# A change to a kernel

A Trainium2 kernel in Tile for eight cores. Each change is traced through the code before it is run; then its result is given, and at the end why.

## The inputs

From the reference program:

~~~python
D_MODEL = 1024
BATCH = 1
SEQ = 1024
DEPTH = 1
D_MIX = 2 * D_MODEL
D_SSM = D_MIX // 2
SSM_HEAD_DIM = 64
SSM_HEADS = D_SSM // SSM_HEAD_DIM
SSM_GROUPS = 2
SSM_HEADS_PER_GROUP = SSM_HEADS // SSM_GROUPS
D_STATE = 128
D_CONV = 5
CHUNK = 128
D_XBC = D_SSM + 2 * SSM_GROUPS * D_STATE
D_ATTN = D_MIX - D_SSM
ATTN_HEADS = 8
ATTN_HEAD_DIM = D_ATTN // ATTN_HEADS // 2
ATTN_V_DIM = 2 * ATTN_HEAD_DIM
Q_BLOCK = 128
D_IN_PROJ = D_SSM + D_XBC + 2 * SSM_HEADS + 4 * D_ATTN
ALPHA = (2.0 * DEPTH) ** 0.25
BETA = (8.0 * DEPTH) ** -0.25
LN_EPS = 1e-5
RMS_EPS = 1e-5
kernel_name = "hybrid_ssd_diffattn_deepnorm_encoder"
_first_inputs = setup_float32
_narrow_inputs = setup_float32
~~~

## The kernel

This version passes the check below.

~~~python
import numpy as np
import ml_dtypes
import concourse.bass as bass
from concourse import mybir
from concourse.libnrt import PhysicalAddress, get_dma_mask_from_physical, logical_to_physical_core_id
AF = mybir.ActivationFunctionType
ALU = mybir.AluOpType
AX = mybir.AxisListType
BF = mybir.dt.bfloat16
F32 = mybir.dt.float32
ALLC = ("core_a", "core_b", "hbm")
GROUPS = [list(range(8))]
ALPHA = 2.0 ** 0.25
EPS = 1e-5
LAM_INIT = 0.8 - 0.6
GUARD = 3600.0
def input_shard_spec():
    return {
        "x": (None, ALLC, None),
        "A_log_fwd": (None, ALLC),
        "A_log_bwd": (None, ALLC),
        "dt_bias_fwd": (None, ALLC),
        "dt_bias_bwd": (None, ALLC),
        "D_skip": (None, ALLC),
    }
def _const_tables():
    pos = np.arange(1024)
    blk, off = pos // 128, pos % 128
    qrow = np.zeros((64, 1024), np.float32)
    for i in range(8):
        ind = (blk == i).astype(np.float32)
        qrow[i] = ind
        qrow[8 + i] = ind
        qrow[16 + i] = ind * off
    krow = np.zeros((8, 64, 1024), np.float32)
    dtile = np.zeros((8, 128, 256), np.float32)
    ar = np.arange(128)
    for h in range(8):
        slope = 2.0 ** -(h + 1)
        for i in range(8):
            s = np.sign(i - blk).astype(np.float32)
            krow[h, i] = -slope * s * 128 * (i - blk)
            krow[h, 8 + i] = slope * s * off
            krow[h, 16 + i] = -slope * s
        krow[h, 32:40] = 1.0
        dtile[h, :, 0:128] = -slope * np.abs(ar[:, None] - ar[None, :])
        dtile[h, :, 128:256] = np.exp(dtile[h, :, 0:128])
    up = (ar[:, None] <= ar[None, :]).astype(np.float32)
    lo = (ar[:, None] >= ar[None, :]).astype(np.float32)
    misc = np.concatenate([np.eye(128, dtype=np.float32), ((ar[:, None] % 32) == np.arange(8)[None, :]).astype(np.float32)], axis=1)
    b = ml_dtypes.bfloat16
    return qrow.astype(b), krow.astype(b), dtile.astype(b), misc.astype(b), np.concatenate([np.eye(128, dtype=np.float32), up, lo, np.ones((128, 128), np.float32)], axis=1)
def kernel(tc, ins, outs):
    nc = tc.nc
    out = outs[0]
    qrow_n, krow_n, dtile_n, misc_n, miscf_n = _const_tables()
    qrow_d = nc.inline_tensor(qrow_n, name="c_qrow")
    krow_d = nc.inline_tensor(krow_n, name="c_krow")
    dtile_d = nc.inline_tensor(dtile_n, name="c_dtile")
    misc_d = nc.inline_tensor(misc_n, name="c_misc")
    miscf_d = nc.inline_tensor(miscf_n, name="c_miscf")
    scr = nc.dram_tensor("scr_rows", [32, 128], F32)
    x, w_in, w_out = ins["x"], ins["w_in"], ins["w_out"]
    pid = nc.sync.partition_id()
    grp = pid // 4
    vpid = nc.vector.partition_id()
    import contextlib
    with contextlib.ExitStack() as st:
        pool = st.enter_context(tc.sbuf_pool(name="sb", bufs=1))
        wk = st.enter_context(tc.sbuf_pool(name="wk", bufs=2))
        pa = st.enter_context(tc.psum_pool(name="pa", bufs=2))
        pb = st.enter_context(tc.psum_pool(name="pb", bufs=4))
        st.enter_context(nc.allow_non_contiguous_dma(reason="column slices"))
        st.enter_context(nc.allow_low_precision(reason="bf16 kernel"))
        SHARE = {"tbc": "ga4", "res1": "g4a", "res2": "wxs", "res3": "ga5", "res0": "xt", "xac": "pT0", "M": "woB",  "xt": "xt", "E": "g8b", "sq2": "pT1", "us": "g2", "R0": "ga4", "R1": "ga5","R2":"ga6","R3":"ga7", "fin0": "hT0", "fin1": "hT1", "fin2": "hT2", "fin3": "hT3", "zt": "pT0", "hw": "g4a", "H0": "g4a", "H1": "wxs", "wbb": "g2c", "wcc": "g4b", "wqk": "g4c", "xe": "g4b", "usq": "g4c",
                 "bca": "g8", "rows": "g8", "dg": "g4d", "cbm": "g4d", "wtm": "g6", "yt": "g6", "cbr": "g4d", "xp": "g2", "u": "g2", "uT": "g2c", "xsT": "g2c", "yT": "g2c"}
        def T(name, shape, dt=BF):
            return pool.tile(shape, dt, name=name, tag=SHARE.get(name, name))
        def PA(dt=F32):
            return pa.tile([128, 1024], dt, name="psa", tag="A")
        def PB(shape, dt=F32):
            return pb.tile(shape, dt, name="psb", tag="B")
        ms = tc.manual_schedule()
        st.enter_context(ms)
        zt = T("zt", [128, 512])
        nc.vector.memset(zt[:], 0.0)
        epsc = T("epsc", [128, 1], F32)
        nc.vector.memset(epsc[:], EPS)
        dmy = T("dmy", [1, 8])
        nc.vector.memset(dmy[:, bass.ds(vpid, 1)], 0.0)
        hTs = [T("hT%d" % q, [128, 10, 2, 128]) for q in range(4)]
        hTr = [T("hTr%d" % q, [128, 2, 128]) for q in range(4)]
        for q in range(4):
            nc.gpsimd.memset(hTs[q][:, 0, :, 126:128], 0.0)
            nc.gpsimd.memset(hTs[q][:, 9, :, 0:2], 0.0)
        dts = T("dts", [128, 8, 4], F32)
        dtr = T("dtr", [128, 8, 4], F32)
        NCH = 4
        ch = [hTs[s][:, 1:9, :, :].rearrange("p r k t -> p r (k t)") for s in range(NCH)]
        cmh = tc.collective(replica_groups=GROUPS, shared_outs=list(ch) + [dtr[:]], sems=NCH + 1)
        cch = cmh.__enter__()
        nc.scalar.preload_act_table_set("natural_log_exp_and_others")
        xt = T("xt", [128, 1024])
        nc.sync.dma_start(out=xt[:, 0:512], in_=x[0, :, 0:512])
        nc.scalar.dma_start(out=xt[:, 512:1024], in_=x[0, :, 512:1024])
        cmisc = T("cmisc", [128, 136])
        nc.sync.dma_start(out=cmisc[:], in_=misc_d[:, :])
        smr = T("smr", [64, 128])
        nc.scalar.dma_start(out=smr[0:8, :], in_=ins["ln_emb_g"][:].rearrange("(k p) -> k p", p=128))
        nc.scalar.dma_start(out=smr[8:16, :], in_=ins["ln_emb_b"][:].rearrange("(k p) -> k p", p=128))
        ident, bmask = cmisc[:, 0:128], cmisc[:, 128:136]
        smc = T("smc", [32, 128])
        def wslice(col, n=128):
            return w_in[0, :, bass.ds(col, n)].rearrange("(k p) c -> p k c", p=128)
        wdt = T("wdt", [128, 8, 32])
        nc.scalar.dma_start(out=wdt[:], in_=w_in[0, :, 2560:2592].rearrange("(k p) c -> p k c", p=128))
        par = T("par", [128, 10])
        smb = T("smb", [1, 2, 128])
        wxs = T("wxs", [128, 8, 128])
        nc.sync.dma_start(out=wxs[:], in_=wslice(1024 + 128 * pid))
        wbb = T("wbb", [128, 8, 128])
        wcc = T("wcc", [128, 8, 128])
        nc.sync.dma_start(out=wbb[:], in_=wslice(2048 + 128 * grp))
        for j in range(2):
            nc.sync.dma_start(out=smc[5 + 5 * j:10 + 5 * j, :], in_=ins["conv_w"][0, :, bass.ds(1024 + 256 * j + 128 * grp, 128)])
        nc.sync.dma_start(out=smc[0:5, :], in_=ins["conv_w"][0, :, bass.ds(128 * pid, 128)])
        smx = T("smx", [1, 128])
        nc.sync.dma_start(out=smx[:], in_=ins["conv_b"][0:1, bass.ds(128 * pid, 128)])
        nc.sync.dma_start(out=smb[:], in_=ins["conv_b"][0:1, bass.ds(1024 + 128 * grp, 384)].rearrange("a (j c) -> a j c", c=128)[:, 0:3:2, :])
        neghalf = T("neghalf", [128, 8], F32)
        nc.gpsimd.memset(neghalf[:], -0.5)
        hrow = T("hrow", [1, 256])
        nc.gpsimd.memset(hrow[:], 0.5)
        va = T("va", [128, 8, 130])
        nc.gpsimd.memset(va[:, :, 128:130], 1.0)
        oq = T("oq", [128, 4])
        nc.gpsimd.memset(oq[:], 0.0)
        nc.gpsimd.memset(oq[:, 0:1], 1.0)
        nc.gpsimd.memset(oq[:, 3:4], 1.0)
        mx32 = T("mx32", [32, 32], F32)
        nc.gpsimd.memset(mx32[:], 0.0)
        xp = T("xp", [128, 1028])
        nc.gpsimd.memset(xp[:, 0:2], 0.0)
        nc.gpsimd.memset(xp[:, 1026:1028], 0.0)
        def rsqrt(dst, src, n, scale):
            tmp = wk.tile([128, n], F32, name="rs_t%d" % n)
            nc.vector.tensor_scalar(tmp[:], src, scale, EPS, op0=ALU.mult, op1=ALU.add)
            nc.gpsimd.tensor_tensor(dst, tmp[:], neghalf[:, 0:n], op=ALU.pow)
        def arsqrt(dst, src, scale):
            nc.scalar.activation(dst, src, AF.Ln, bias=epsc[:], scale=scale)
            nc.scalar.activation(dst, dst, AF.Exp, scale=-0.5)
        st1 = T("st1", [128, 2, 6], F32)
        mv1 = T("mv1", [128, 2], F32)
        rs1 = T("rs1", [128, 1], F32)
        for i in range(2):
            nc.vector.bn_stats(st1[:, i, :], xt[:, i * 512:(i + 1) * 512])
        nc.vector.bn_aggr(mv1[:], st1[:].rearrange("p a b -> p (a b)"))
        arsqrt(rs1[:], mv1[:, 1:2], 1.0)
        xn = T("xn", [128, 1024])
        pwm = PA()
        for i in range(10):
            nc.tensor.matmul(pwm[:, 0:512], lhsT=zt[:, 0:128], rhs=zt[:], start=True, stop=True)
        pgb = PA(BF)
        nc.tensor.transpose(pgb[:, 0:16], smr[0:16, :], ident[0:16, 0:16])
        gb = T("gb", [128, 16], F32)
        nc.scalar.copy(gb[:], pgb[:, 0:16])
        ptx = [PB([128, 256], BF) for q in range(4)]
        def ptk(k):
            return ptx[2 * (k // 4) + k % 2][:, (k % 4) // 2 * 128:(k % 4) // 2 * 128 + 128]
        for s in range(2):
            nc.vector.tensor_scalar(xn[:, s * 512:(s + 1) * 512], xt[:, s * 512:(s + 1) * 512], mv1[:, 0:1], rs1[:], op0=ALU.subtract, op1=ALU.mult)
        for k in range(8):
            nc.tensor.transpose(ptk(k), xn[:, k * 128:(k + 1) * 128], ident)
        for i in range(5):
            nc.tensor.matmul(pwm[:, 0:512], lhsT=zt[:, 0:128], rhs=zt[:], start=True, stop=True)
        for k in (0, 2, 4, 6):
            nc.vector.tensor_scalar(hTr[k // 2][:, k % 2, :], ptk(k), gb[:, k:k + 1], gb[:, 8 + k:9 + k], op0=ALU.mult, op1=ALU.add)
        for k in (1, 3, 5, 7):
            nc.scalar.activation(hTr[k // 2][:, k % 2, :], ptk(k), AF.Identity, bias=gb[:, 8 + k:9 + k], scale=gb[:, k:k + 1])
        for j, n in ((2, "dt_bias_fwd"), (3, "dt_bias_bwd"), (0, "A_log_fwd"), (1, "A_log_bwd"), (4, "D_skip")):
            nc.scalar.dma_start(out=par[:, 2 * j:2 * j + 2], in_=ins[n][0:1, :].to_broadcast([128, 2]))
        for s in range(NCH):
            n = cch.remote_dma_broadcast_einops(ch[s], hTr[s][:].rearrange("p k t -> p (k t)"), remote_sem=cch.sems[s], repeat="R p f -> S p R f")
            cch.wait_inc(cch.sems[s], n, acquire=[ch[s]])
        psd = PB([128, 32])
        for k in range(8):
            nc.tensor.matmul(psd[:], lhsT=hTr[k // 2][:, k % 2, :], rhs=wdt[:, k, :], start=(k == 0), stop=(k == 7))
        nc.vector.tensor_copy(dts[:].rearrange("p c (d h) -> p d c h", d=2), psd[:].rearrange("p (d c h) -> p d c h", d=2, c=8))
        n = cch.remote_dma_broadcast_einops(dtr[:], dts[:], remote_sem=cch.sems[NCH], rearrange="R p S f -> S p R f")
        cch.wait_inc(cch.sems[NCH], n, acquire=[dtr[:]])
        cmh.__exit__(None, None, None)
        for i in range(5):
            nc.tensor.matmul(pwm[:, 0:512], lhsT=zt[:, 0:128], rhs=zt[:], start=True, stop=True)
        psm = PB([128, 64], BF)
        nc.tensor.transpose(psm[:, 0:15], smc[0:15, :], ident[0:15, 0:15])
        cwh = T("cwh", [128, 16], F32)
        nc.scalar.mul(cwh[:, 0:15], psm[:, 0:15], 0.5)
        wqk = T("wqk", [128, 8, 256])
        wtm = T("wtm", [128, 8, 384])
        nc.gpsimd.tensor_copy(wcc[0:1, 0, 0:1], hTs[0][0:1, 1, 0, 0:1])
        dg = T("dg", [128, 3, 5, 128])
        for j in (1, 2):
            for k in range(5):
                nc.gpsimd.tensor_scalar(dg[:, j, k, :], ident, cwh[:, 5 * j + k:5 * j + k + 1], 1.0, op0=ALU.mult, op1=ALU.mult)
        nc.sync.dma_start(out=wcc[:], in_=wslice(2304 + 128 * grp))
        nc.sync.dma_start(out=wqk[:, :, 0:128], in_=wslice(2592 + 128 * pid))
        nc.sync.dma_start(out=wqk[:, :, 128:256], in_=wslice(3616 + 128 * pid))
        cmf = T("cmf", [128, 512], F32)
        nc.sync.dma_start(out=cmf[:], in_=miscf_d[:, :])
        identf, upf, lof, onesf = (cmf[:, i * 128:(i + 1) * 128] for i in range(4))
        nc.sync.dma_start(out=wtm[:, :, 0:128], in_=wslice(5664 + 128 * pid))
        nc.sync.dma_start(out=wtm[:, :, 128:256], in_=wslice(0 + 128 * pid))
        nc.sync.dma_start(out=wtm[:, :, 256:384], in_=wslice(4640 + 128 * pid))
        qa = [T("qa0", [128, 1024]), T("qa1", [128, 1024])]
        ka = [T("ka0", [128, 1024]), T("ka1", [128, 1024])]
        nc.sync.dma_start(out=qa[0][64:128, :], in_=qrow_d[:, :])
        nc.sync.dma_start(out=qa[1][0:64, :], in_=qrow_d[:, :])
        kr = krow_d[bass.ds(pid, 1), :, :].rearrange("a p c -> (a p) c")
        nc.sync.dma_start(out=ka[0][64:128, :], in_=kr)
        nc.sync.dma_start(out=ka[1][0:64, :], in_=kr)
        dtile = T("dtile", [128, 256])
        nc.sync.dma_start(out=dtile[:], in_=dtile_d[bass.ds(pid, 1), :, :].rearrange("a p c -> (a p) c"))
        def hrhs(k, half):
            return hTs[k // 2][:, 1 + 4 * half:5 + 4 * half, k % 2, :]
        w4 = vpid % 4
        hw = T("hw", [128, 8, 260])
        psx = PA()
        psbc = [PB([128, 260]) for j in range(2)]
        for s in range(4):
            ks = slice(2 * s, 2 * s + 2)
            for a in range(2):
                nc.vector.tensor_copy(hw[:, ks, 2 + a * 128:130 + a * 128], hTs[s][:, bass.ds(2 * w4 + 1 + a, 1), :, :].rearrange("p r k t -> p (r k) t"))
            nc.vector.tensor_copy(hw[:, ks, 0:2], hTs[s][:, bass.ds(2 * w4, 1), :, 126:128].rearrange("p r k t -> p (r k) t"))
            nc.vector.tensor_copy(hw[:, ks, 258:260], hTs[s][:, bass.ds(2 * w4 + 3, 1), :, 0:2].rearrange("p r k t -> p (r k) t"))
            for half in range(2):
                for k in range(2 * s, 2 * s + 2):
                    nc.tensor.matmul(psx[:, half * 512:(half + 1) * 512], lhsT=wxs[:, k, :], rhs=hrhs(k, half), start=(k == 0), stop=(k == 7))
            for k in range(2 * s, 2 * s + 2):
                nc.tensor.matmul(psbc[0][:], lhsT=wbb[:, k, :], rhs=hw[:, k, :], start=(k == 0), stop=(k == 7))
        psmx = PB([128, 2], BF)
        nc.tensor.transpose(psmx[:, 0:1], smx[:], ident[0:1, 0:1])
        nc.scalar.mul(cwh[:, 15:16], psmx[:, 0:1], 0.5)
        nc.scalar.copy(xp[:, 2:514], psx[:, 0:512])
        nc.scalar.copy(xp[:, 514:1026], psx[:, 512:1024])
        bcp = T("bcp", [128, 2, 260])
        bco = T("bco", [128, 2, 256])
        bca = T("bca", [128, 8, 512])
        bcT = T("bcT", [128, 4, 2, 256])
        vgrp = vpid // 4
        def BT(c):
            return bcT[:, c // 2, 0, (c % 2) * 128:(c % 2) * 128 + 128]
        def CT(c):
            return bcT[:, c // 2, 1, (c % 2) * 128:(c % 2) * 128 + 128]
        xtm = T("xtm", [128, 8, 128])
        btm = T("btm", [128, 8, 128])
        xsT = T("xsT", [128, 1024])
        pbc = {}
        def bconv(j):
            ps = PB([128, 256])
            for k in range(5):
                nc.tensor.matmul(ps[:], lhsT=dg[:, 1 + j, k, :], rhs=bcp[:, j, k:k + 256], start=(k == 0), stop=False)
            nc.tensor.matmul(ps[:], lhsT=smb[0:1, j, :], rhs=hrow[:], start=False, stop=True)
            pbc[j] = ps
        tbc = T("tbc", [128, 2, 256], F32)
        def bsilu(j):
            nc.scalar.activation(tbc[:, j, :], pbc[j][:], AF.Tanh)
            nc.vector.scalar_tensor_tensor(bco[:, j, :], in0=tbc[:, j, :], scalar=1.0, in1=pbc[j][:], op0=ALU.add, op1=ALU.mult)
        xac = T("xac", [128, 2, 1024], F32)
        def xconv(k):
            if k == 0:
                nc.vector.tensor_scalar(xac[:, 0, :], xp[:, 0:1024], cwh[:, 0:1], cwh[:, 15:16], op0=ALU.mult, op1=ALU.add)
            else:
                nc.vector.scalar_tensor_tensor(xac[:, 0, :], in0=xp[:, k:k + 1024], scalar=cwh[:, k:k + 1], in1=xac[:, 0, :], op0=ALU.mult, op1=ALU.add)
        def proj_half(ps, j, half, k0=0, k1=8):
            for k in range(k0, k1):
                nc.tensor.matmul(ps[:, 0:512], lhsT=wqk[:, k, j * 128:(j + 1) * 128], rhs=hrhs(k, half), start=(k == 0), stop=(k == 7))
        nc.vector.tensor_copy(bcp[:, 0, :], psbc[0][:])
        pfil = PB([128, 512])
        def filler(n):
            for i in range(n):
                nc.tensor.matmul(pfil[:], lhsT=wxs[:, 0, :], rhs=hrhs(0, 0), start=True, stop=True)
        filler(2)
        aneg = T("aneg", [128, 4], F32)
        parf = T("parf", [128, 2], F32)
        nc.scalar.activation(aneg[:], par[:, 0:4], AF.Exp)
        dtx = T("dtx", [128, 4, 8], F32)
        nc.vector.tensor_tensor(dtx[:], dtr[:].rearrange("p t j -> p j t"), par[:, 4:8].unsqueeze(2).to_broadcast([128, 4, 8]), op=ALU.add)
        dta_ = T("dtabs", [128, 32], F32)
        dtxf = dtx[:].rearrange("p a b -> p (a b)")
        nc.vector.scalar_tensor_tensor(dta_[:], in0=dtxf, scalar=-1.0, in1=dtxf, op0=ALU.mult, op1=ALU.max)
        nc.scalar.activation(dta_[:], dta_[:], AF.Exp, scale=-1.0)
        nc.scalar.activation(dta_[:], dta_[:], AF.Ln, bias=1.0)
        xconv(0)
        nc.vector.tensor_scalar(aneg[:], aneg[:], -1.0, None, op0=ALU.mult)
        dt = T("dt", [128, 4, 8], F32)
        dtf = dt[:].rearrange("p a b -> p (a b)")
        nc.vector.scalar_tensor_tensor(dtf, in0=dtxf, scalar=0.0, in1=dta_[:], op0=ALU.max, op1=ALU.add)
        dtA = T("dtA", [128, 4, 8], F32)
        nc.vector.tensor_tensor(dtA[:], dt[:], aneg[:].unsqueeze(2).to_broadcast([128, 4, 8]), op=ALU.mult)
        dtAf = dtA[:].rearrange("p a b -> p (a b)")
        lnd = T("lnd", [128, 32], F32)
        nc.vector.tensor_copy(parf[:], par[:, 8:10])
        nc.vector.tensor_scalar(lnd[:], dtf, 1e-30, None, op0=ALU.max)
        nc.scalar.activation(lnd[:], lnd[:], AF.Ln)
        nc.scalar.preload_act_table_set("exp_and_others")
        bconv(0)
        filler(1)
        for k in range(8):
            nc.tensor.matmul(psbc[1][:], lhsT=wcc[:, k, :], rhs=hw[:, k, :], start=(k == 0), stop=(k == 7))
        nc.vector.tensor_copy(bcp[:, 1, :], psbc[1][:])
        bsilu(0)
        sq2 = T("sq2", [128, 2, 1024])
        sqq, sqk = sq2[:, 0, :], sq2[:, 1, :]
        psq = [PA()]
        proj_half(psq[0], 0, 0)
        def qev(half, what):
            hs = slice(512 * half, 512 * half + 512)
            p_ = psq[half][:, 0:512]
            if what == 0:
                nc.scalar.mul(qa[0][0:64, hs], p_[0:64, :], 0.125)
            elif what == 1:
                nc.scalar.mul(qa[1][64:128, hs], p_[64:128, :], 0.125)
            else:
                nc.scalar.activation(sqq[:, hs], p_, AF.Square, scale=0.125)
        def kev(half, what):
            hs = slice(512 * half, 512 * half + 512)
            p_ = psk[half][:, 0:512]
            if what == 0:
                nc.scalar.activation(sqk[:, hs], p_, AF.Square)
            elif what == 1:
                nc.scalar.copy(ka[1][64:128, hs], p_[64:128, :])
            else:
                nc.scalar.copy(ka[0][0:64, hs], p_[0:64, :])
        qev(0, 0)
        qev(0, 1)
        xconv(1)
        ps = PB([128, 64])
        nc.tensor.matmul(ps[:, 0:16], lhsT=upf, rhs=dtAf[:, 0:16], start=True, stop=True)
        nc.tensor.matmul(ps[:, 16:32], lhsT=lof, rhs=dtAf[:, 16:32], start=True, stop=True)
        nc.tensor.matmul(ps[:, 32:64], lhsT=onesf, rhs=dtAf, start=True, stop=True)
        cs = T("cs", [128, 64], F32)
        nc.vector.tensor_copy(cs[:], ps[:])
        bconv(1)
        bsilu(1)
        qev(0, 2)
        with tc.collective(replica_groups=GROUPS, shared_outs=[bca[:]], sems=1) as cc:
            (r,) = cc.sems
            n = cc.remote_dma_broadcast_einops(bca[:], bco[:].rearrange("p a b -> p (a b)"), remote_sem=r, repeat="R p f -> S p R f")
            cc.wait_inc(r, n, acquire=[bca[:]])
        xconv(2)
        psq.append(PA())
        proj_half(psq[1], 0, 1, 0, 4)
        csT = PB([32, 128])
        nc.tensor.transpose(csT[:], cs[:, 0:32], identf)
        proj_half(psq[1], 0, 1, 4, 8)
        psk = [PA()]
        proj_half(psk[0], 1, 0)
        csr = T("csr", [32, 128], F32)
        nc.vector.tensor_copy(csr[:], csT[:])
        nc.sync.dma_start(out=scr[:, :], in_=csr[:])
        al = T("al", [128, 32], F32)
        nal = T("nal", [128, 32], F32)
        nc.vector.tensor_tensor(al[:], cs[:, 0:32], lnd[:], op=ALU.subtract)
        tmp32 = T("tmp32", [128, 32], F32)
        nc.vector.tensor_tensor(tmp32[:], cs[:, 32:64], al[:], op=ALU.subtract)
        ee = T("ee", [128, 96], F32)
        for w in range(3):
            qev(1, w)
        nc.scalar.activation(ee[:, 64:96], tmp32[:], AF.Exp)
        nc.scalar.activation(ee[:, 0:64], cs[:], AF.Exp)
        ee3 = ee[:].rearrange("p (a c) -> p a c", c=8)
        nc.vector.tensor_scalar(nal[:], al[:], -1.0, None, op0=ALU.mult)
        xconv(3)
        xconv(4)
        kev(0, 0)
        kev(0, 1)
        nc.scalar.activation(xac[:, 1, :], xac[:, 0, :], AF.Tanh)
        kev(0, 2)
        mneg = T("mneg", [128, 2, 128], F32)
        for d, m in enumerate((upf, lof)):
            nc.gpsimd.tensor_scalar(mneg[:, d, :], m, 1e30, -1e30, op0=ALU.mult, op1=ALU.add)
        M = T("M", [128, 4, 8, 128], F32)
        nc.vector.scalar_tensor_tensor(xsT[:], in0=xac[:, 1, :], scalar=1.0, in1=xac[:, 0, :], op0=ALU.add, op1=ALU.mult)
        nc.vector.tensor_copy(bcT[:].rearrange("p w a t -> p w (a t)"), bca[:, bass.ds(4 * vgrp, 4), :])
        psk.append(PA())
        proj_half(psk[1], 1, 1)
        R = [T("R%d" % j, [128, 8, 128], F32) for j in range(4)]
        scf = scr[:, :].rearrange("a b -> (a b)").unsqueeze(0)
        for j in range(4):
            nc.sync.dma_start(out=R[j][:].rearrange("p a b -> p (a b)"), in_=scf[:, j * 1024:(j + 1) * 1024].to_broadcast([128, 1024]))
        lqk = T("lqk", [128, 4, 64])
        for j, n in enumerate(("lambda_q1", "lambda_k1", "lambda_q2", "lambda_k2")):
            nc.sync.dma_start(out=lqk[:, j, :], in_=ins[n][0:1, :].to_broadcast([128, 64]))
        smg = T("smg", [16, 128])
        nc.sync.dma_start(out=smg[0:8, :], in_=ins["ssm_norm_g"][0, :].rearrange("(k p) -> k p", p=128))
        nc.sync.dma_start(out=smg[8:9, :], in_=ins["subln_g"][0:1, :])
        rows = T("rows", [128, 4, 1024])
        for j, n in enumerate(("ln_emb_g", "ln_emb_b")):
            nc.sync.dma_start(out=rows[:, j, :], in_=ins[n][:].unsqueeze(0).to_broadcast([128, 1024]))
        for j, n in enumerate(("ln_g", "ln_b")):
            nc.sync.dma_start(out=rows[:, 2 + j, :], in_=ins[n][0:1, :].to_broadcast([128, 1024]))
        E = T("E", [128, 32, 128])
        woA = T("woA", [128, 8, 1024])
        for j in range(2):
            nc.sync.dma_start(out=woA[:, 4 * j:4 * j + 4, :], in_=w_out[0, 512 * j:512 * (j + 1), :].rearrange("(k p) c -> p k c", p=128))
        for j4 in range(4):
            nc.gpsimd.tensor_tensor(M[:, j4], mneg[:, j4 // 2, :].unsqueeze(1).to_broadcast([128, 8, 128]),
                                    nal[:, 8 * j4:8 * j4 + 8].unsqueeze(2).to_broadcast([128, 8, 128]), op=ALU.add)
        def RM(j4):
            nc.gpsimd.tensor_tensor(R[j4][:], R[j4][:], M[:, j4], op=ALU.add)
        def EE(j4):
            nc.scalar.activation(E[:, 8 * j4:8 * j4 + 8, :], R[j4][:], AF.Exp)
        xe = T("xe", [128, 8, 2, 128])
        x4 = xtm[:].rearrange("p c (h q) -> p c h q", h=2)
        dId = T("dId", [128, 2, 128])
        def DI(h):
            nc.gpsimd.tensor_tensor(E[:, 8 * h:8 * h + 8, :], E[:, 8 * h:8 * h + 8, :], dId[:, h, :].unsqueeze(1).to_broadcast([128, 8, 128]), op=ALU.add)
        for w in range(3):
            kev(1, w)
        def EM(j4):
            nc.vector.tensor_tensor(E[:, 8 * j4:8 * j4 + 8, :], E[:, 8 * j4:8 * j4 + 8, :], cbr[:], op=ALU.mult)
        H = [T("H%d" % d, [128, 8, 128]) for d in range(2)]
        nc.gpsimd.memset(H[0][:, 0, :], 0.0)
        nc.gpsimd.memset(H[1][:, 7, :], 0.0)
        stps = [T("ss%d" % q, [128, 2, 256]) for q in range(4)]
        def ST(q):
            ps = PB([128, 2, 256])
            for c in range(2):
                nc.tensor.matmul(ps[:, c, :], lhsT=btm[:, 2 * q + c, :], rhs=xe[:, 2 * q + c, :, :].rearrange("p d f -> p (d f)"), start=True, stop=True)
            nc.scalar.copy(stps[q][:], ps[:])
        def HREC(k, d):
            src = (k - 1) if d == 0 else (8 - k)
            dst = k if d == 0 else (7 - k)
            eng = nc.vector
            for h in range(2):
                eng.scalar_tensor_tensor(
                    H[d][:, dst, h * 64:(h + 1) * 64], in0=H[d][:, src, h * 64:(h + 1) * 64],
                    scalar=ee3[:, 4 + 2 * d + h, src:src + 1],
                    in1=stps[src // 2][:, src % 2, d * 128 + h * 64:d * 128 + (h + 1) * 64], op0=ALU.mult, op1=ALU.add)
        gz = T("gz", [128, 8, 256])
        nlam = T("nlam", [128, 1], F32)
        fl = T("fl", [1, 1], mybir.dt.int32)
        mt = T("mt", [32, 32], F32)
        pst_ = {}
        th_ = [T("th%d" % i, [128, 256], F32) for i in range(2)]
        def TM(t, k0=0, k1=8):
            if k0 == 0:
                pst_[t] = PB([128, 384])
            ps = pst_[t]
            for k in range(k0, k1):
                nc.tensor.matmul(ps[:], lhsT=hTs[k // 2][:, 1 + t, k % 2, :], rhs=wtm[:, k, :], start=(k == 0), stop=(k == 7))
        def TME(t):
            ps = pst_[t]
            th = th_[t % 2]
            nc.scalar.activation(th[:], ps[:, 0:256], AF.Tanh, scale=0.5)
            nc.scalar.copy(va[:, t, 0:128], ps[:, 256:384])
        def TMG(t):
            ps = pst_[t]
            th = th_[t % 2]
            nc.vector.scalar_tensor_tensor(gz[:, t, :], in0=th[:], scalar=1.0, in1=ps[:, 0:256], op0=ALU.add, op1=ALU.mult)
        TM(0)
        TME(0)
        ps = PB([128, 1024], BF)
        for c in range(8):
            nc.tensor.transpose(ps[:, c * 128:(c + 1) * 128], xsT[:, c * 128:(c + 1) * 128], ident)
        nc.vector.tensor_copy(xtm[:].rearrange("p c f -> p (c f)"), ps[:])
        psn = PB([128, 256])
        for t in range(8):
            nc.tensor.matmul(psn[:, t:t + 1], lhsT=sqq[:, t * 128:(t + 1) * 128], rhs=va[:, 0, 128:129], start=True, stop=True)
        for t in range(8):
            nc.tensor.matmul(psn[:, 8 + t:9 + t], lhsT=sqk[:, t * 128:(t + 1) * 128], rhs=va[:, 0, 128:129], start=True, stop=True)
        mx2 = T("mx2", [128, 2], F32)
        nc.vector.tensor_reduce(mx2[:], psn[:, 0:16].rearrange("p (a t) -> p a t", a=2), axis=AX.X, op=ALU.max)
        TMG(0)
        def XE(d, h):
            s2 = ee3[:, 8 + 2 * d + h, :].unsqueeze(2).to_broadcast([128, 8, 64])
            (nc.vector if d else nc.gpsimd).tensor_tensor(xe[:, :, d, h * 64:(h + 1) * 64], x4[:, :, h, :], s2, op=ALU.mult)
        woB = T("woB", [128, 8, 1024])
        for j in range(2):
            nc.sync.dma_start(out=woB[:, 4 * j:4 * j + 4, :], in_=w_out[0, 1024 + 512 * j:1024 + 512 * (j + 1), :].rearrange("(k p) c -> p k c", p=128))
        XE(0, 0)
        XE(0, 1)
        RM(0)
        TM(1, 0, 4)
        psm2 = psn[0:2, 128:256]
        nc.tensor.transpose(psm2, mx2[:], identf)
        TM(1, 4, 8)
        nc.vector.tensor_reduce(mx32[0:2, 0:1], psm2, axis=AX.X, op=ALU.max)
        nc.vector.transpose(mt[:], mx32[:])
        nc.vector.tensor_scalar(fl[:], mt[0:1, 0:1], mt[0:1, 1:2], GUARD, op0=ALU.mult, op1=ALU.is_gt)
        XE(1, 0)
        for j4 in (1, 2, 3):
            RM(j4)
        for h in range(2):
            nc.gpsimd.tensor_scalar(dId[:, h, :], ident, parf[:, h:h + 1], 1.0, op0=ALU.mult, op1=ALU.mult)
        TME(1)
        TMG(1)
        psbt = PB([128, 1024], BF)
        for c in range(8):
            nc.tensor.transpose(psbt[:, c * 128:(c + 1) * 128], BT(c), ident)
        cbr = T("cbr", [128, 8, 128])
        for q in range(2):
            ps = PB([128, 4, 128])
            for c in range(4):
                nc.tensor.matmul(ps[:, c, :], lhsT=BT(4 * q + c), rhs=CT(4 * q + c), start=True, stop=True)
            nc.scalar.copy(cbr[:, 4 * q:4 * q + 4, :], ps[:])
        rv = nc.values_load(fl[0:1, 0:1], engines=[mybir.EngineType.PE, mybir.EngineType.DVE], min_val=0, max_val=1, skip_runtime_bounds_check_because="flag is 0 or 1")
        mxc = T("mxc", [128, 128], F32)
        mrow = T("mrow", [128, 128])
        with tc.If(rv > 0):
            nc.vector.memset(mxc[:], 0.0)
            for r_, base in ((0, 96), (1, 32)):
                for i in range(8):
                    ps = PA()
                    for half in range(2):
                        nc.tensor.matmul(ps[:, half * 512:(half + 1) * 512], lhsT=qa[r_][:, i * 128:(i + 1) * 128], rhs=ka[r_][:, half * 512:(half + 1) * 512], start=True, stop=True)
                    nc.tensor.matmul(ps[:, i * 128:(i + 1) * 128], lhsT=ident, rhs=dtile[:, 0:128], start=False, stop=True, skip_group_check=True)
                    nc.vector.tensor_reduce(mxc[:, base + i:base + i + 1], ps[:], axis=AX.X, op=ALU.max)
            ps = PB([128, 128])
            nc.tensor.transpose(ps[:], mxc[:], identf)
            nc.vector.tensor_scalar(mrow[:], ps[:], -1.0, None, op0=ALU.mult)
            for r_, base in ((0, 96), (1, 32)):
                nc.vector.tensor_tensor(qa[r_][base:base + 8, :].rearrange("p (b t) -> p b t", b=8),
                                        mrow[base:base + 8, :].unsqueeze(1).to_broadcast([8, 8, 128]),
                                        bmask[base:base + 8, :].unsqueeze(2).to_broadcast([8, 8, 128]), op=ALU.mult)
        nc.vector.tensor_copy(btm[:].rearrange("p c f -> p (c f)"), psbt[:])
        XE(1, 1)
        pT = [T("pT%d" % h_, [128, 8, 2, 512]) for h_ in range(2)]
        def S(half, J):
            ps = PA()
            for r_ in range(2):
                o_ = ps[:, r_ * 512:(r_ + 1) * 512]
                nc.tensor.matmul(o_, lhsT=ka[r_][:, J * 128:(J + 1) * 128], rhs=qa[r_][:, half * 512:(half + 1) * 512], start=True, stop=True)
            nc.scalar.activation(pT[half][:, J, :, :].rearrange("p a b -> p (a b)"), ps[:], AF.Exp)
        def SD(half, J):
            jj = J % 4
            blk = pT[half][:, J, :, jj * 128:(jj + 1) * 128]
            nc.vector.tensor_tensor(blk, blk, dtile[:, 128:256].unsqueeze(1).to_broadcast([128, 2, 128]), op=ALU.mult)
        o_all = T("o_all", [128, 8, 128])
        ssq = T("ssq", [128, 8], F32)
        rs_o = T("rs_o", [128, 8], F32)
        ya = T("ya", [128, 8, 128])
        av_ = {}
        def AVM(i, r_):
            half, ii = i // 4, i % 4
            if r_ == 0:
                av_[i] = PB([128, 2, 256])
            ps = av_[i]
            for J in range(8):
                nc.tensor.matmul(ps[:, r_, 0:129], lhsT=pT[half][:, J, r_, ii * 128:(ii + 1) * 128], rhs=va[:, J, 0:129], start=(J == 0), stop=(J == 7))
        def AV(i):
            AVM(i, 0)
            AVM(i, 1)
            AVE(i)
        def AVE(i):
            ps = av_[i]
            rr = wk.tile([128, 2], F32, name="rr")
            nc.vector.reciprocal(rr[:], ps[:, :, 128])
            t1 = wk.tile([128, 128], F32, name="t1")
            if True:
                nc.vector.tensor_scalar(t1[:], ps[:, 1, 0:128], rr[:, 1:2], nlam[:], op0=ALU.mult, op1=ALU.mult)
            nc.vector.scalar_tensor_tensor(o_all[:, i, :], in0=ps[:, 0, 0:128], scalar=rr[:, 0:1], in1=t1[:], op0=ALU.mult, op1=ALU.add)
        def AVS(i):
            sq = wk.tile([128, 128], BF, name="sq")
            nc.scalar.activation(sq[:], o_all[:, i, :], AF.Square, accum_out=ssq[:, i:i + 1])
        def YA(i0, i1):
            for i in range(i0, i1):
                nc.vector.scalar_tensor_tensor(ya[:, i, :], in0=o_all[:, i, :], scalar=rs_o[:, i:i + 1], in1=gz[:, i, 0:128], op0=ALU.mult, op1=ALU.mult)
        def YAP0(i0, i1):
            nc.gpsimd.tensor_tensor(ya[:, i0:i1, :], o_all[:, i0:i1, :], gz[:, i0:i1, 0:128], op=ALU.mult)
        def YAP1(i0, i1):
            for i in range(i0, i1):
                nc.gpsimd.tensor_scalar(ya[:, i, :], ya[:, i, :], rs_o[:, i:i + 1], 1.0, op0=ALU.mult, op1=ALU.mult)
        yt = T("yt", [128, 8, 2, 128])
        def YOFF(q):
            ps = PB([128, 2, 4, 64])
            for c in range(2):
                cc_ = 2 * q + c
                for d in range(2):
                    nc.tensor.matmul(ps[:, c, 2 * d:2 * d + 2, :].rearrange("p a b -> p (a b)"), lhsT=CT(cc_), rhs=H[d][:, cc_, :], start=True, stop=True)
            for c in range(2):
                cc_ = 2 * q + c
                nc.vector.tensor_tensor(yt[:, cc_, :, :].rearrange("p d (h f) -> p (d h) f", h=2), ps[:, c, :, :],
                                        ee3[:, 0:4, cc_].unsqueeze(2).to_broadcast([128, 4, 64]), op=ALU.mult)
        u = T("u", [128, 8, 128])
        def YD(q):
            ps = PB([128, 4, 128])
            sl = slice(4 * q, 4 * q + 4)
            nc.tensor.matmul(ps[:], lhsT=ident, rhs=yt[:, sl, 0, :], start=True, stop=False, skip_group_check=True)
            for c in range(4):
                cc_ = 4 * q + c
                for d in range(2):
                    for h in range(2):
                        nc.tensor.matmul(ps[:, c, h * 64:(h + 1) * 64], lhsT=E[:, (2 * d + h) * 8 + cc_, :], rhs=xtm[:, cc_, h * 64:(h + 1) * 64], start=False, stop=(c == 3 and d == 1 and h == 1), skip_group_check=True)
            nc.vector.tensor_tensor(u[:, sl, :], ps[:], gz[:, sl, 128:256], op=ALU.mult)
        hres = T("hres", [128, 1024], F32)
        usq = T("usq", [128, 8, 128])
        us = T("us", [128, 8, 128])
        S(0, 0)
        TM(2)
        TME(2)
        ST(0)
        ST(3)
        TMG(2)
        SD(0, 0)
        HREC(1, 0)
        HREC(1, 1)
        EE(0)
        TM(3)
        TME(3)
        ST(1)
        ST(2)
        TMG(3)
        HREC(2, 0)
        HREC(2, 1)
        HREC(3, 0)
        HREC(3, 1)
        lm = T("lm", [128, 2, 64], F32)
        nc.vector.tensor_tensor(lm[:], lqk[:, 0:4:2, :], lqk[:, 1:4:2, :], op=ALU.mult)
        lsum = T("lsum", [128, 2], F32)
        nc.vector.tensor_reduce(lsum[:], lm[:], axis=AX.X, op=ALU.add)
        S(0, 1)
        EE(1)
        TM(4)
        TME(4)
        HREC(4, 0)
        HREC(4, 1)
        TMG(4)
        SD(0, 1)
        EM(0)
        DI(0)
        S(0, 2)
        TM(5)
        TME(5)
        HREC(5, 0)
        HREC(5, 1)
        TMG(5)
        SD(0, 2)
        EM(1)
        DI(1)
        HREC(6, 0)
        HREC(6, 1)
        S(0, 3)
        TM(6)
        TME(6)
        HREC(7, 0)
        HREC(7, 1)
        TMG(6)
        SD(0, 3)
        nc.scalar.activation(lsum[:], lsum[:], AF.Exp)
        S(0, 4)
        EE(2)
        TM(7)
        TME(7)
        TMG(7)
        nc.vector.tensor_tensor(nlam[:], lsum[:, 1:2], lsum[:, 0:1], op=ALU.subtract)
        nc.vector.tensor_scalar(nlam[:], nlam[:], -LAM_INIT, None, op0=ALU.add)
        S(0, 5)
        YOFF(0)
        S(0, 6)
        YOFF(1)
        YOFF(2)
        S(0, 7)
        EE(3)
        YOFF(3)
        EM(2)
        psg = PB([128, 16], BF)
        nc.tensor.transpose(psg[:, 0:9], smg[0:9, :], ident[0:9, 0:9])
        for q in range(2):
            nc.gpsimd.tensor_tensor(yt[:, 4 * q:4 * q + 4, 0, :], yt[:, 4 * q:4 * q + 4, 0, :], yt[:, 4 * q:4 * q + 4, 1, :], op=ALU.add)
        gsf = T("gsf", [128, 9], F32)
        nc.vector.tensor_scalar(gsf[:, 0:8], psg[:, 0:8], 0.5, None, op0=ALU.mult)
        nc.vector.tensor_scalar(gsf[:, 8:9], psg[:, 8:9], 0.5 * (1.0 - LAM_INIT), None, op0=ALU.mult)
        nc.gpsimd.tensor_tensor(hres[:], xn[:], rows[:, 0, :], op=ALU.mult)
        nc.gpsimd.tensor_tensor(hres[:], hres[:], rows[:, 1, :], op=ALU.add)
        nc.gpsimd.tensor_scalar(hres[:], hres[:], ALPHA, 1.0, op0=ALU.mult, op1=ALU.mult)
        uT = T("uT", [128, 8, 128])
        uR = T("uR", [128, 8, 128])
        S(1, 4)
        for J in range(8):
            if J < 7:
                S(1, (J + 5) % 8)
            if J == 0:
                EM(3)
            if J in (2, 4):
                AVS(J // 2 - 1)
            AVM(J // 2, J % 2)
            if J == 2:
                YD(0)
            if J == 3:
                YD(1)
            if J < 4:
                SD(1, J + 4)
            if J % 2:
                AVE(J // 2)
            if J == 4:
                pst = PB([128, 1024], BF)
                for c in range(8):
                    nc.tensor.transpose(pst[:, c * 128:(c + 1) * 128], u[:, c, :], ident)
                nc.vector.tensor_copy(uT[:].rearrange("p c f -> p (c f)"), pst[:])
                with tc.collective(replica_groups=GROUPS, shared_outs=[uR[:]], sems=1) as cc:
                    (r,) = cc.sems
                    n = cc.remote_dma_broadcast_einops(uR[:], uT[:], remote_sem=r, rearrange="R p S f -> S p R f")
                    cc.wait_inc(r, n, acquire=[uR[:]])
            if J == 4:
                rsqrt(rs_o[:, 0:2], ssq[:, 0:2], 2, 1.0 / 128)
                YAP0(0, 2)
                YAP1(0, 2)
            if J == 5:
                nc.gpsimd.tensor_tensor(usq[:], uR[:], uR[:], op=ALU.mult)
        for j in range(8):
            nc.vector.tensor_scalar(us[:, j, :], uR[:, j, :], gsf[:, j:j + 1], None, op0=ALU.mult)
        nc.scalar.preload_act_table_set("natural_log_exp_and_others")
        AVS(2)
        AVS(3)
        arsqrt(rs_o[:, 2:4], ssq[:, 2:4], 1.0 / 128)
        YAP0(2, 4)
        YAP1(2, 4)
        psy = [PB([128, 512], BF) for q in range(2)]
        yT = T("yT", [128, 8, 128])
        for i in range(4, 8):
            AVM(i, 0)
            AVM(i, 1)
            AVE(i)
            AVS(i)
            if i == 6:
                arsqrt(rs_o[:, 6:7], ssq[:, 6:7], 1.0 / 128)
            if i == 5:
                arsqrt(rs_o[:, 4:6], ssq[:, 4:6], 1.0 / 128)
                YAP0(4, 6)
                YAP1(4, 6)
        psr = PB([128, 2])
        for g in range(2):
            for j in range(4):
                nc.tensor.matmul(psr[:, g:g + 1], lhsT=usq[:, 4 * g + j, :], rhs=va[:, 0, 128:129], start=(j == 0), stop=(j == 3))
        for c in range(4):
            nc.tensor.transpose(psy[0][:, c * 128:(c + 1) * 128], ya[:, c, :], ident)
        arsqrt(rs_o[:, 7:8], ssq[:, 7:8], 1.0 / 128)
        rs_u = T("rs_u", [128, 2], F32)
        arsqrt(rs_u[:], psr[:], 1.0 / 2048)
        nc.vector.tensor_scalar(yT[:, 0:4, :].rearrange("p c f -> p (c f)"), psy[0][:], gsf[:, 8:9], None, op0=ALU.mult)
        YA(6, 8)
        def SSMOUT(g):
            ps = PA()
            for hf in range(2):
                for j in range(4):
                    nc.tensor.matmul(ps[:, hf * 512:(hf + 1) * 512], lhsT=us[:, 4 * g + j, :], rhs=woA[:, 4 * g + j, hf * 512:(hf + 1) * 512], start=(j == 0), stop=(j == 3))
            return ps
        pg0 = SSMOUT(0)
        for c in range(4, 8):
            nc.tensor.transpose(psy[1][:, (c - 4) * 128:(c - 3) * 128], ya[:, c, :], ident)
        nc.vector.tensor_scalar(yT[:, 4:8, :].rearrange("p c f -> p (c f)"), psy[1][:], gsf[:, 8:9], None, op0=ALU.mult)
        yR = T("yR", [128, 8, 128])
        with tc.collective(replica_groups=GROUPS, shared_outs=[yR[:]], sems=1) as cc:
            (r,) = cc.sems
            n = cc.remote_dma_broadcast_einops(yR[:], yT[:], remote_sem=r, rearrange="R p S f -> S p R f")
            cc.wait_inc(r, n, acquire=[yR[:]])
        pg1 = SSMOUT(1)
        for g, ps in ((0, pg0), (1, pg1)):
            nc.vector.scalar_tensor_tensor(hres[:], in0=ps[:], scalar=rs_u[:, g:g + 1], in1=hres[:], op0=ALU.mult, op1=ALU.add)
        st2 = T("st2", [128, 8, 6], F32)
        def out_piece(c0, c1):
            ps = PB([128, 512])
            cs_ = slice(c0, c1)
            for j in range(8):
                nc.tensor.matmul(ps[:, 0:c1 - c0], lhsT=yR[:, j, :], rhs=woB[:, j, cs_], start=(j == 0), stop=(j == 7))
            nc.vector.tensor_tensor(hres[:, cs_], ps[:, 0:c1 - c0], hres[:, cs_], op=ALU.add)
            for q in range(c0 // 128, c1 // 128):
                nc.vector.bn_stats(st2[:, q, :], hres[:, 128 * q:128 * q + 128])
        for c0, c1 in ((0, 256), (256, 512), (512, 768), (768, 896), (896, 1024)):
            out_piece(c0, c1)
        mv2 = T("mv2", [128, 2], F32)
        rs2 = T("rs2", [128, 1], F32)
        nc.vector.bn_aggr(mv2[:], st2[:].rearrange("p a b -> p (a b)"))
        arsqrt(rs2[:], mv2[:, 1:2], 1.0)
        res = [T("res%d" % h, [128, 256]) for h in range(4)]
        fin = [T("fin%d" % h, [128, 8, 256]) for h in range(4)]
        nb = T("nb", [128, 1], F32)
        g2, b2 = rows[:, 2, :], rows[:, 3, :]
        sl = [slice(256 * q, 256 * q + 256) for q in range(4)]
        def lng(q):
            nc.vector.scalar_tensor_tensor(hres[:, sl[q]], in0=hres[:, sl[q]], scalar=mv2[:, 0:1], in1=g2[:, sl[q]], op0=ALU.subtract, op1=ALU.mult)
        def lnb(q):
            nc.vector.scalar_tensor_tensor(res[q][:], in0=hres[:, sl[q]], scalar=rs2[:], in1=b2[:, sl[q]], op0=ALU.mult, op1=ALU.add)
        lng(0)
        lnb(0)
        nc.vector.scalar_tensor_tensor(nb[:], in0=mv2[:, 0:1], scalar=-1.0, in1=rs2[:], op0=ALU.mult, op1=ALU.mult)
        for q in (2, 3):
            nc.scalar.activation(res[q][:], hres[:, sl[q]], AF.Identity, bias=nb[:], scale=rs2[:])
        lng(1)
        lnb(1)
        for q in (2, 3):
            nc.vector.tensor_tensor(res[q][:], res[q][:], g2[:, sl[q]], op=ALU.mult)
            nc.vector.tensor_tensor(res[q][:], res[q][:], b2[:, sl[q]], op=ALU.add)
        with tc.collective(replica_groups=GROUPS, shared_outs=[f[:] for f in fin], sems=4) as cc:
            for arm in tc.SwitchCoreId([mybir.EngineType.Pool], n=128):
                rank = arm.logical % 8
                dst = logical_to_physical_core_id(arm.logical - rank, arm.node_id_4, trn_type="TRN2")
                pad = PhysicalAddress.from_phys(dst, node_id=arm.node_id_4)
                mask = get_dma_mask_from_physical(int(arm) % 128, dst)
                if rank != 0:
                    for h in range(4):
                        cc.remote_dma(fin[h][:, rank, :], res[h][:], remote_sem=cc.sems[h], pid=pad.pnc, routing_id=pad.rid, dma_engine_mask=mask)
                else:
                    cc.wait_entry_barrier(synchronizes=[f[:] for f in fin])
                    for h in range(4):
                        tot = 0
                        for r in range(1, 8):
                            src = logical_to_physical_core_id(arm.logical + r, arm.node_id_4, trn_type="TRN2")
                            tot += get_dma_mask_from_physical(src, dst).bit_count()
                        cc.wait_inc(cc.sems[h], tot, acquire=[fin[h][:]])
        orr = out[0, :, :].rearrange("(t p) d -> p t d", p=128)
        with tc.If(pid == 0):
            def own(h):
                nc.sync.dma_start(out=orr[:, 0, sl[h]], in_=res[h][:])
            def rest(h):
                nc.sync.dma_start(out=orr[:, 1:8, sl[h]], in_=fin[h][:, 1:8, :])
            own(0)
            own(1)
            rest(0)
            own(2)
            own(3)
            rest(1)
            rest(2)
            rest(3)
~~~

## The check

Each version is built for the chip and then run in the instruction-level simulator with its race detector on. The run must end, and the outputs must be finite and agree with the reference within bounds. A version can fail by a data race, a semaphore race, a deadlock, NaN or inf, wrong values, a read of memory that it has not written, or a refusal by the build. The simulator fills memory that was never written with NaN and refuses most reads of bytes that still belong to an earlier tile. Tile gives a tile its slot at its first write; tiles of one tag take their slots in the order in which the code first writes them, while other ready work may be reordered; a deadlock over slots is found when the kernel is built. The race detector takes semaphore waits and drains, with what follows from them, as order. Queue order serves between TensorE's matmuls and transposes, except in the row-tile case below; on another engine it does not order a compute instruction's write after an earlier compute instruction's read, whatever the distance. It also counts as data races, when nothing orders them, two engines on one PSUM bank and 32-partition quadrant, reads included; two matmuls from different row tiles of one tiling mode into one bank and quadrant; and two Pool instructions in which different Q7 cores both read or both write the same 16 partitions, the cores being counted from each operand's start partition. A wait on an engine's compute instruction covers its earlier compute instructions. Most reads of SBUF or PSUM bytes last written under another tensor's name are refused, padding included.

## Change 1, to the kernel above

~~~diff
--- before.py
+++ after.py
@@ -391,9 +391,9 @@
         lqk = T("lqk", [128, 4, 64])
         for j, n in enumerate(("lambda_q1", "lambda_k1", "lambda_q2", "lambda_k2")):
             nc.sync.dma_start(out=lqk[:, j, :], in_=ins[n][0:1, :].to_broadcast([128, 64]))
-        smg = T("smg", [16, 128])
-        nc.sync.dma_start(out=smg[0:8, :], in_=ins["ssm_norm_g"][0, :].rearrange("(k p) -> k p", p=128))
-        nc.sync.dma_start(out=smg[8:9, :], in_=ins["subln_g"][0:1, :])
+        smg = T("smg", [2, 128])
+        nc.sync.dma_start(out=smg[0:1, :], in_=ins["ssm_norm_g"][0:1, bass.ds(128 * pid, 128)])
+        nc.sync.dma_start(out=smg[1:2, :], in_=ins["subln_g"][0:1, :])
         rows = T("rows", [128, 4, 1024])
         for j, n in enumerate(("ln_emb_g", "ln_emb_b")):
             nc.sync.dma_start(out=rows[:, j, :], in_=ins[n][:].unsqueeze(0).to_broadcast([128, 1024]))
@@ -595,7 +595,11 @@
             nc.vector.tensor_tensor(u[:, sl, :], ps[:], gz[:, sl, 128:256], op=ALU.mult)
         hres = T("hres", [128, 1024], F32)
         usq = T("usq", [128, 8, 128])
-        us = T("us", [128, 8, 128])
+        usum = T("usum", [128, 8], F32)
+        def USQ(q):
+            nc.gpsimd.tensor_tensor(usq[:, 4 * q:4 * q + 4, :], u[:, 4 * q:4 * q + 4, :], u[:, 4 * q:4 * q + 4, :], op=ALU.mult)
+        def USR(q):
+            nc.vector.tensor_reduce(usum[:, 4 * q:4 * q + 4], usq[:, 4 * q:4 * q + 4, :], axis=AX.X, op=ALU.add)
         S(0, 0)
         TM(2)
         TME(2)
@@ -632,6 +636,7 @@
         S(0, 2)
         TM(5)
         TME(5)
+        EE(2)
         HREC(5, 0)
         HREC(5, 1)
         TMG(5)
@@ -643,13 +648,13 @@
         S(0, 3)
         TM(6)
         TME(6)
+        EE(3)
         HREC(7, 0)
         HREC(7, 1)
         TMG(6)
         SD(0, 3)
         nc.scalar.activation(lsum[:], lsum[:], AF.Exp)
         S(0, 4)
-        EE(2)
         TM(7)
         TME(7)
         TMG(7)
@@ -661,21 +666,17 @@
         YOFF(1)
         YOFF(2)
         S(0, 7)
-        EE(3)
         YOFF(3)
         EM(2)
         psg = PB([128, 16], BF)
-        nc.tensor.transpose(psg[:, 0:9], smg[0:9, :], ident[0:9, 0:9])
+        nc.tensor.transpose(psg[:, 0:2], smg[0:2, :], ident[0:2, 0:2])
         for q in range(2):
             nc.gpsimd.tensor_tensor(yt[:, 4 * q:4 * q + 4, 0, :], yt[:, 4 * q:4 * q + 4, 0, :], yt[:, 4 * q:4 * q + 4, 1, :], op=ALU.add)
-        gsf = T("gsf", [128, 9], F32)
-        nc.vector.tensor_scalar(gsf[:, 0:8], psg[:, 0:8], 0.5, None, op0=ALU.mult)
-        nc.vector.tensor_scalar(gsf[:, 8:9], psg[:, 8:9], 0.5 * (1.0 - LAM_INIT), None, op0=ALU.mult)
-        nc.gpsimd.tensor_tensor(hres[:], xn[:], rows[:, 0, :], op=ALU.mult)
-        nc.gpsimd.tensor_tensor(hres[:], hres[:], rows[:, 1, :], op=ALU.add)
-        nc.gpsimd.tensor_scalar(hres[:], hres[:], ALPHA, 1.0, op0=ALU.mult, op1=ALU.mult)
-        uT = T("uT", [128, 8, 128])
-        uR = T("uR", [128, 8, 128])
+        gsf = T("gsf", [128, 2], F32)
+        nc.vector.tensor_scalar(gsf[:, 0:1], psg[:, 0:1], 0.5, None, op0=ALU.mult)
+        nc.vector.tensor_scalar(gsf[:, 1:2], psg[:, 1:2], 0.5 * (1.0 - LAM_INIT), None, op0=ALU.mult)
+        uT = T("uT", [128, 8, 130])
+        uR = T("uR", [128, 8, 130])
         S(1, 4)
         for J in range(8):
             if J < 7:
@@ -687,8 +688,10 @@
             AVM(J // 2, J % 2)
             if J == 2:
                 YD(0)
+                USQ(0)
             if J == 3:
                 YD(1)
+                USQ(1)
             if J < 4:
                 SD(1, J + 4)
             if J % 2:
@@ -697,7 +700,10 @@
                 pst = PB([128, 1024], BF)
                 for c in range(8):
                     nc.tensor.transpose(pst[:, c * 128:(c + 1) * 128], u[:, c, :], ident)
-                nc.vector.tensor_copy(uT[:].rearrange("p c f -> p (c f)"), pst[:])
+                USR(0)
+                nc.vector.tensor_scalar(uT[:, :, 0:128], pst[:].rearrange("p (c f) -> p c f", f=128), gsf[:, 0:1], None, op0=ALU.mult)
+                USR(1)
+                nc.vector.tensor_copy(uT[:, :, 128:130].bitcast(F32), usum[:].unsqueeze(2))
                 with tc.collective(replica_groups=GROUPS, shared_outs=[uR[:]], sems=1) as cc:
                     (r,) = cc.sems
                     n = cc.remote_dma_broadcast_einops(uR[:], uT[:], remote_sem=r, rearrange="R p S f -> S p R f")
@@ -706,16 +712,18 @@
                 rsqrt(rs_o[:, 0:2], ssq[:, 0:2], 2, 1.0 / 128)
                 YAP0(0, 2)
                 YAP1(0, 2)
-            if J == 5:
-                nc.gpsimd.tensor_tensor(usq[:], uR[:], uR[:], op=ALU.mult)
-        for j in range(8):
-            nc.vector.tensor_scalar(us[:, j, :], uR[:, j, :], gsf[:, j:j + 1], None, op0=ALU.mult)
+        nc.gpsimd.tensor_tensor(hres[:], xn[:], rows[:, 0, :], op=ALU.mult)
+        nc.gpsimd.tensor_tensor(hres[:], hres[:], rows[:, 1, :], op=ALU.add)
+        nc.gpsimd.tensor_scalar(hres[:], hres[:], ALPHA, 1.0, op0=ALU.mult, op1=ALU.mult)
         nc.scalar.preload_act_table_set("natural_log_exp_and_others")
         AVS(2)
         AVS(3)
         arsqrt(rs_o[:, 2:4], ssq[:, 2:4], 1.0 / 128)
         YAP0(2, 4)
         YAP1(2, 4)
+        rs_u = T("rs_u", [128, 2], F32)
+        nc.vector.tensor_reduce(rs_u[:], uR[:, :, 128:130].bitcast(F32).rearrange("p (g j) a -> p g (j a)", g=2), axis=AX.X, op=ALU.add)
+        arsqrt(rs_u[:], rs_u[:], 1.0 / 2048)
         psy = [PB([128, 512], BF) for q in range(2)]
         yT = T("yT", [128, 8, 128])
         for i in range(4, 8):
@@ -729,27 +737,21 @@
                 arsqrt(rs_o[:, 4:6], ssq[:, 4:6], 1.0 / 128)
                 YAP0(4, 6)
                 YAP1(4, 6)
-        psr = PB([128, 2])
-        for g in range(2):
-            for j in range(4):
-                nc.tensor.matmul(psr[:, g:g + 1], lhsT=usq[:, 4 * g + j, :], rhs=va[:, 0, 128:129], start=(j == 0), stop=(j == 3))
         for c in range(4):
             nc.tensor.transpose(psy[0][:, c * 128:(c + 1) * 128], ya[:, c, :], ident)
         arsqrt(rs_o[:, 7:8], ssq[:, 7:8], 1.0 / 128)
-        rs_u = T("rs_u", [128, 2], F32)
-        arsqrt(rs_u[:], psr[:], 1.0 / 2048)
-        nc.vector.tensor_scalar(yT[:, 0:4, :].rearrange("p c f -> p (c f)"), psy[0][:], gsf[:, 8:9], None, op0=ALU.mult)
+        nc.vector.tensor_scalar(yT[:, 0:4, :].rearrange("p c f -> p (c f)"), psy[0][:], gsf[:, 1:2], None, op0=ALU.mult)
         YA(6, 8)
         def SSMOUT(g):
             ps = PA()
             for hf in range(2):
                 for j in range(4):
-                    nc.tensor.matmul(ps[:, hf * 512:(hf + 1) * 512], lhsT=us[:, 4 * g + j, :], rhs=woA[:, 4 * g + j, hf * 512:(hf + 1) * 512], start=(j == 0), stop=(j == 3))
+                    nc.tensor.matmul(ps[:, hf * 512:(hf + 1) * 512], lhsT=uR[:, 4 * g + j, 0:128], rhs=woA[:, 4 * g + j, hf * 512:(hf + 1) * 512], start=(j == 0), stop=(j == 3))
             return ps
         pg0 = SSMOUT(0)
         for c in range(4, 8):
             nc.tensor.transpose(psy[1][:, (c - 4) * 128:(c - 3) * 128], ya[:, c, :], ident)
-        nc.vector.tensor_scalar(yT[:, 4:8, :].rearrange("p c f -> p (c f)"), psy[1][:], gsf[:, 8:9], None, op0=ALU.mult)
+        nc.vector.tensor_scalar(yT[:, 4:8, :].rearrange("p c f -> p (c f)"), psy[1][:], gsf[:, 1:2], None, op0=ALU.mult)
         yR = T("yR", [128, 8, 128])
         with tc.collective(replica_groups=GROUPS, shared_outs=[yR[:]], sems=1) as cc:
             (r,) = cc.sems
~~~

### Trace

1. Hunks in diff order.
 - `smg` becomes [2,128]: row 0 is this core's 128 norm gains, row 1 is `subln_g`.
 - `us` (tag g2) goes. `usum` [128,8] F32 is new, with helpers `USQ` (Pool, into `usq`, tag g4c) and `USR` (DVE).
 - `EE(2)` moves behind `TME(5)` and `EE(3)` behind `TME(6)`.
 - `psg` transposes two rows, and `gsf` is [128,2]. The three `hres` Pool lines leave this place. `uT` (tag g2c) and `uR` become [128,8,130].
 - `USQ(0)` and `USQ(1)` are called at J=2 and J=3.
 - At J=4 the gain is applied while `pst` is evacuated, and `usum` is written into columns 128:130 through a bitcast.
 - The square of `uR` and the `us` loop go. The `hres` lines return after the loop, and `rs_u` comes from a DVE reduce of `uR`.
 - `psr` (PSUM tag B) and its 8 matmuls go. `SSMOUT` reads `uR[:, j, 0:128]`, and `yT` uses `gsf[:, 1:2]`.

2. Gains. Does moving the gain to the sender keep each feature with its own gain? Before, `gsf[:, j]` was row j of `ssm_norm_g` viewed as 8×128, applied to the block from replica j. Now replica `pid` loads `bass.ds(128 * pid, 128)`: core 0 takes 0..127, core 3 takes 384..511, core 7 takes 896..1023. `pst` has features on partitions, so the [128,1] scalar falls on features. The factor 0.5 stays in `gsf[:, 0:1]`, and the bf16 rounding of u·gain is the same as in the removed `us`. Values agree.

3. `psg`. `nc.tensor.transpose(psg[:, 0:2], smg[0:2, :], ident[0:2, 0:2])` reads two rows, both loaded by sync DMAs. Two bf16 columns fill one aligned word. The Trainium skill's PSUM page says a 2-byte transpose writes pairs and is right where pairs are aligned words, which holds here. `gsf` reads columns 0 and 1, both written.

4. Sums. `u` has tokens on partitions, then chunk, then feature. `USR(q)` reduces the feature axis to `usum[token, chunk]`, for chunks 0..3 and then 4..7, so all eight columns are written. `rearrange="R p S f -> S p R f"` sends chunk S to core S, so `uR[token, R, 128:130]` holds replica R's sum for the receiving core's tokens. `g=2` gives R=0..3 and R=4..7, the same groups as `4 * g + j` in the removed matmuls. The squares are taken before the gain, as before, so 1/2048 still means 512 features times the factor 4. No value fault.

5. Layout. A row of `uT` per chunk is 130×2 = 260 bytes, and the sum starts at byte 256. 256/4 = 64 and 260/4 = 65 are whole numbers, so every F32 access is 4-byte aligned: chunk 0 at 256, chunk 3 at 1036, chunk 7 at 2076, ending at 2080. The tile is full: columns 0:128 from `pst`, 128:130 from `usum`, both under `uT`. No unwritten byte is sent.

6. Could the bitcast or rearrange be refused? `[128,8,2]` bf16 becomes `[128,8,1]` F32 with steps 65 and 1. `"p (g j) a -> p g (j a)"` merges a dimension of size 1 with one of step 65; the result is expressible as step 65, count 4. The printed lines do not show how the builder treats a unit inner dimension in a merge. The operand itself is legal, so this remains a residual risk.

7. Could raw F32 halves travelling as bf16 count as NaN? The low half of a sum may carry a bf16 NaN pattern. The remote DMA moves bytes with equal dtypes on both sides, so it does no arithmetic on them. The engine reads those bytes only through the F32 view; `SSMOUT` takes `0:128` only. Whether the simulator inspects DMA payloads is not printed, so this too stays a small risk.

8. Pool and DVE order. `YD(0)` writes u[0:4] on DVE, `USQ(0)` on Pool reads it, and `USR(0)` on DVE at J=4 reads `usq`. Each crossing gets a semaphore from Tile. Is there a cycle? Before `USQ(0)` Pool holds the `DI` calls and the `yt` adds, which depend on earlier DVE work. `USQ(1)` follows `YD(1)`, and `rsqrt` follows at J=4. DVE waits only for Pool work already unblocked. All Pool operands start at partition 0, so each Q7 core keeps its own 16 partitions.

9. Slots. `usq` shares g4c with `wqk`, whose last reader is `proj_half(psk[1], 1, 1)`, long before. `u` shares g2 with `xp`, last read in `xconv(4)`. g2c holds `wbb`, `xsT`, `uT`, `yT` in that write order; `uT` raises it from 2048 to 2080 bytes. `uR` grows by 32 bytes and `usum` adds 32, so growth is trivial. `yT` still follows the send of `uT`. No slot cycle appears.

10. `EE` moves. `EE(2)` reads `R[2]` after `RM(2)`, and `EE(3)` reads `R[3]` after `RM(3)`; both Pool calls are issued before `S(0, 0)` and rest on earlier inputs. The E parts 16:24 and 24:32 are disjoint from what `EM(0)`, `DI(0)`, `EM(1)` and `DI(1)` touch. `EM(2)` and `EM(3)` still follow. Both run before the switch of the activation table.

11. `hres` is its own tag; `xn` and `rows` are still live, and its three Pool writes precede the DVE additions of `pg0` and `pg1`.

12. `rs_u`. The DVE reduce waits for `uR`; then `Ln` and `Exp` on ACT run in place elementwise with semaphores. The send of `uT` comes earlier on every core and does not depend on that reduce, so there is no cross-core wait. Removing `psr` frees a B slot; `psy[0]` follows `av_` tiles that `AVE` has released. PE reads `uR` directly, so its wait must come from `acquire=[uR[:]]`, and Tile tracks that access. `rs_u` scales the SSM output later, as before.

13. Weighing. No ordering or value fault follows from the printed lines. The riskiest new access is the F32 tail of `uR`; `nc.vector.tensor_copy(uT[:, :, 128:130].bitcast(F32), usum[:].unsqueeze(2))` supplies it, aligned, before the broadcast. A pass is expected, with a build refusal of the unit-dimension merge as the main alternative and a payload NaN check behind it.

Verdict before the run: it passes the check (chance of passing: 73 in 100).

### Result

The version produced NaN or inf.

~~~text
concourse.bass_interp.WorkerFailure: Worker process crashed during simulation: 1 (exit code 1), 2 (exit code 1), 3 (exit code 1), 4 (exit code 1), 5 (exit code 1), 8 (exit code 1)
Worker 1 raised bass_rust.NonfiniteError: uT_935 has 1 nan elements, 0.006009615384615385%
(The other workers' errors are in this exception's `raised`, and on stderr.)
~~~

## Trying a fix

Step 7 found this: in `uT_935`, 1 of 128 × 130 = 16640 elements, one chunk's send, is 0.0060096%. A bf16 view exposes the sum's low half as NaN. F32 tiles mend it, since each word's exponent is its high half: a finite bf16 or the sum's own.

~~~diff
--- before.py
+++ after.py
@@ -676,6 +676,6 @@
         nc.vector.tensor_scalar(gsf[:, 0:1], psg[:, 0:1], 0.5, None, op0=ALU.mult)
         nc.vector.tensor_scalar(gsf[:, 1:2], psg[:, 1:2], 0.5 * (1.0 - LAM_INIT), None, op0=ALU.mult)
-        uT = T("uT", [128, 8, 130])
-        uR = T("uR", [128, 8, 130])
+        uT = T("uT", [128, 8, 65], F32)
+        uR = T("uR", [128, 8, 65], F32)
         S(1, 4)
         for J in range(8):
@@ -702,7 +702,7 @@
                     nc.tensor.transpose(pst[:, c * 128:(c + 1) * 128], u[:, c, :], ident)
                 USR(0)
-                nc.vector.tensor_scalar(uT[:, :, 0:128], pst[:].rearrange("p (c f) -> p c f", f=128), gsf[:, 0:1], None, op0=ALU.mult)
+                nc.vector.tensor_scalar(uT[:, :, 0:64].bitcast(BF), pst[:].rearrange("p (c f) -> p c f", f=128), gsf[:, 0:1], None, op0=ALU.mult)
                 USR(1)
-                nc.vector.tensor_copy(uT[:, :, 128:130].bitcast(F32), usum[:].unsqueeze(2))
+                nc.vector.tensor_copy(uT[:, :, 64:65], usum[:].unsqueeze(2))
                 with tc.collective(replica_groups=GROUPS, shared_outs=[uR[:]], sems=1) as cc:
                     (r,) = cc.sems
@@ -723,5 +723,5 @@
         YAP1(2, 4)
         rs_u = T("rs_u", [128, 2], F32)
-        nc.vector.tensor_reduce(rs_u[:], uR[:, :, 128:130].bitcast(F32).rearrange("p (g j) a -> p g (j a)", g=2), axis=AX.X, op=ALU.add)
+        nc.vector.tensor_reduce(rs_u[:], uR[:, :, 64:65].rearrange("p (g j) a -> p g (j a)", g=2), axis=AX.X, op=ALU.add)
         arsqrt(rs_u[:], rs_u[:], 1.0 / 2048)
         psy = [PB([128, 512], BF) for q in range(2)]
@@ -747,5 +747,5 @@
             for hf in range(2):
                 for j in range(4):
-                    nc.tensor.matmul(ps[:, hf * 512:(hf + 1) * 512], lhsT=uR[:, 4 * g + j, 0:128], rhs=woA[:, 4 * g + j, hf * 512:(hf + 1) * 512], start=(j == 0), stop=(j == 3))
+                    nc.tensor.matmul(ps[:, hf * 512:(hf + 1) * 512], lhsT=uR[:, 4 * g + j, 0:64].bitcast(BF), rhs=woA[:, 4 * g + j, hf * 512:(hf + 1) * 512], start=(j == 0), stop=(j == 3))
             return ps
         pg0 = SSMOUT(0)
~~~

Sender and receiver now view the payload as F32, like the passing `dts` send, and no finite bf16 pair or finite sum forms a NaN or infinity there. Rows stay at 260 bytes, so space, byte positions and send counts are unchanged. The new risk is the bitcast from F32 to bf16 on sliced operands; the reverse direction already built. A race that the crash hid remains possible, but the trace's ordering gives no sign of one. Chance of passing: 85 in 100.

The patched version passed the check.

The run confirms the F32 view: both sliced bitcasts built, the sends were accepted and the values agree. The patched version was not run on a chip. The bytes sent are the same as before, so the patch quiets the check without curing a fault that a chip would meet. It gives up nothing of the change, adds no instruction, and no other printed place packs F32 into bf16. Its lines were tested only together.

## Why change 1 failed

The deciding rule is read from the message, whose percentage fits the bf16 elements of one send, and from the patch that passed: the data of a send with no reduce is checked for finiteness in the dtype through which the send views it, whether or not anything computes with it. Before the change `uT` held only bf16 results, and the F32 data of `dts` went out as F32, so no view split a word.

On a chip only the checker objects: the transfer has bf16 on both sides with no reduce, so it copies bytes, and the F32 view at the receiver restores the finite sum.

The trace in hindsight. Step 7 asked the right question and closed it wrongly. It said "The remote DMA moves bytes with equal dtypes on both sides, so it does no arithmetic on them", which is the chip's view, and left the simulator's as "a small risk". The step never put a number on it. A low half has all eight of its bf16 exponent bits set in roughly 1 of 256 patterns, if its bits are spread evenly. With 128 by 8 sums per core that makes about four such halves, NaN or inf, on each of eight cores, so any check of the bf16 view was almost sure to fire.

Step 13 then ranked a build refusal of the merge first. The build accepted it, since the run reached simulation, so the worry of step 6 about `g (j a)` was empty. The patched version passed with that merge in place, and no second fault showed. The clause "there is no cross-core wait" in step 12 is too strong: the reduce does wait for the peers' sends into `uR`, and what holds is that no such wait is circular.

To carry over. When F32 bits are packed into a bf16 tile through a bitcast and the tile is then sent as bf16, count how many low halves will have exponent bits all ones: about one in 256 if their bits are evenly spread. A single one trips a finiteness check although the F32 value is sound.
